# A change to a kernel

A Trainium2 kernel in Tile for eight cores. Each change is traced through the code before it is run; then its result is given, and at the end why.

## The inputs

From the reference program:

~~~python
D_MODEL = 2048
BATCH = 1
SEQ = 512
DEPTH = 1
MIX_WIDTH = D_MODEL
DIFF_WIDTH = MIX_WIDTH // 2
MLA_WIDTH = MIX_WIDTH - DIFF_WIDTH
DH_DIFF = 64
DV_DIFF = 2 * DH_DIFF
H_DIFF = DIFF_WIDTH // DV_DIFF
QK_NOPE = 128
QK_ROPE = 64
QK_HEAD = QK_NOPE + QK_ROPE
V_MLA = 128
H_MLA = MLA_WIDTH // V_MLA
Q_LORA = 512
KV_LORA = 256
ROPE_THETA = 10000.0
D_FF = ((8 * D_MODEL + 3 * 256 - 1) // (3 * 256)) * 256
REL_BUCKETS = 32
REL_MAX_DIST = 128
Q_BLOCK = 128
EPS = 1e-6
Q_DIFF_COLS = H_DIFF * 2 * DH_DIFF
K_DIFF_COLS = H_DIFF * 2 * DH_DIFF
V_DIFF_COLS = H_DIFF * DV_DIFF
IN_COLS = Q_DIFF_COLS + K_DIFF_COLS + V_DIFF_COLS + Q_LORA + KV_LORA + QK_ROPE
kernel_name = "hybrid_diffattn_mla_adaln_encoder"
_drawn_inputs = setup_float32
def setup_float32(seed: int = 0) -> dict:
    key = jax.random.key(0)
    ks = jax.random.split(key, 24)
    f32 = jnp.float32
    L = DEPTH
    def w(k, shape, fan_in, scale=1.0):
        return jax.random.normal(k, shape, f32) * (scale * fan_in ** -0.5)
    def gain(k, shape):
        return 1.0 + 0.02 * jax.random.normal(k, shape, f32)
    return {
        "x": jax.random.normal(ks[0], (BATCH, SEQ, D_MODEL), f32),
        "c": jax.random.normal(ks[1], (BATCH, D_MODEL), f32),
        "rel_bias": 0.5 * jax.random.normal(ks[2], (REL_BUCKETS, H_DIFF), f32),
        "w_ada": w(ks[3], (L, D_MODEL, 6 * D_MODEL), D_MODEL, 0.5),
        "b_ada": 0.1 * jax.random.normal(ks[4], (L, 6 * D_MODEL), f32),
        "g_norm1": gain(ks[5], (L, D_MODEL)),
        "w_in": w(ks[6], (L, D_MODEL, IN_COLS), D_MODEL),
        "g_q_diff": gain(ks[7], (L, DH_DIFF)),
        "g_k_diff": gain(ks[8], (L, DH_DIFF)),
        "lambda_vecs": 0.1 * jax.random.normal(ks[9], (L, 4, DH_DIFF), f32),
        "g_subln": gain(ks[10], (L, DV_DIFF)),
        "g_q_a": gain(ks[11], (L, Q_LORA)),
        "w_q_b": w(ks[12], (L, Q_LORA, H_MLA * QK_HEAD), Q_LORA),
        "g_kv_a": gain(ks[13], (L, KV_LORA)),
        "w_kv_b": w(ks[14], (L, KV_LORA, H_MLA * (QK_NOPE + V_MLA)), KV_LORA),
        "g_q_mla": gain(ks[15], (L, QK_HEAD)),
        "g_k_mla": gain(ks[16], (L, QK_HEAD)),
        "w_out": w(ks[17], (L, MIX_WIDTH, D_MODEL), MIX_WIDTH),
        "g_norm2": gain(ks[18], (L, D_MODEL)),
        "w_gate": w(ks[19], (L, D_MODEL, D_FF), D_MODEL),
        "w_up": w(ks[20], (L, D_MODEL, D_FF), D_MODEL),
        "w_down": w(ks[21], (L, D_FF, D_MODEL), D_FF),
    }
def setup_float32(seed=0):
    import zlib
    import numpy as np
    out = dict(_drawn_inputs(seed))
    spreads = {}
    factors = {'rel_bias': 3.503,
     'g_norm1': 8.0,
     'g_q_diff': 8.0,
     'g_k_diff': 8.0,
     'lambda_vecs': 8.0,
     'g_subln': 24.239,
     'g_q_a': 8.0,
     'w_q_b': 3.462,
     'g_kv_a': 8.0,
     'g_q_mla': 8.0,
     'g_k_mla': 8.0,
     'g_norm2': 8.0}
    for name, (base, spread) in spreads.items():
        noise = np.random.default_rng([zlib.crc32(name.encode()), seed]).standard_normal(out[name].shape)
        drawn = base * np.exp(spread * noise) if base else spread * noise
        out[name] = __import__('jax').numpy.asarray(drawn.astype(out[name].dtype))
    for name, factor in factors.items():
        out[name] = (out[name] * factor).astype(out[name].dtype)
    return out
def setup_inputs():
    return {k: jnp.asarray(v).astype(jnp.bfloat16) for k, v in setup_float32(0).items()}
~~~

## The kernel

This version passes the check below. Parts that the changes do not touch are left out, as marked.

~~~python
import math
import numpy as np
import ml_dtypes
from concourse import mybir
import concourse.bass as bass
from concourse.expressions import smin
AF = mybir.ActivationFunctionType
ALU = mybir.AluOpType
AX = mybir.AxisListType
BF = mybir.dt.bfloat16
F32 = mybir.dt.float32
FH = mybir.dt.float16
G = [list(range(8))]
EPS = 1e-6
S, D, FF = 512, 2048, 5632
FC = FF // 8
BUCKET_STEPS = [1, 2, 3, 4, 5, 6, 7, 8, 12, 16, 23, 32, 46, 64, 91]
SYNC = mybir.DependencyInfo(mybir.DependencyClass.Sync, mybir.DependencyReason.DATA)
def input_shard_spec():
    e8 = ("core_a", "core_b", "hbm")
    return {
        "rel_bias": (None, e8),
# ... lines 23 to 31 left out
def _consts():
    bf = ml_dtypes.bfloat16
    p = np.arange(128)
    ident = np.eye(128)
    blk = (p[:, None] // 64 == p[None, :] // 64).astype(np.float64)
    ones = np.ones((128, 128))
    perm = np.zeros((128, 128))
    for m in range(64):
        perm[64 + m, m] = 1.0
        perm[64 + (m + 32) % 64, 64 + m] = 1.0
    dup = (p[:, None] % 64 == p[None, :] % 64).astype(np.float64)
    flip = np.eye(128)[::-1]
    cb = np.concatenate([ident, blk, ones, perm, dup, flip], axis=1).astype(bf)
    rel = np.arange(1024) - 511
    buck = sum((np.abs(rel) >= t).astype(np.int64) for t in BUCKET_STEPS) + np.where(rel > 0, 16, 0)
    onehot = -(np.arange(32)[:, None] == buck[None, :]).astype(np.float64)
    inv = (1.0 / (10000.0 ** (np.arange(0, 64, 2, dtype=np.float32) / np.float32(64)))).astype(np.float32)
    ang = inv[:, None] * np.arange(S, dtype=np.float32)[None, :]
    c, s = np.cos(ang), np.sin(ang)
    cs = np.concatenate([c, c, -s, s], axis=0).astype(np.float32)
    return cb, onehot.astype(bf), cs
def kernel(tc, ins, outs):
    nc = tc.nc
    out = outs[0]
    cb_np, oh_np, cs_np = _consts()
    d_cb = nc.inline_tensor(cb_np, name="k_cb")
    d_oh = nc.inline_tensor(oh_np, name="k_oh")
    d_cs = nc.inline_tensor(cs_np, name="k_cs")
    d_f = nc.dram_tensor("k_f", [1, 1024], BF)
    KB = 1024
    from contextlib import ExitStack
    es = ExitStack()
    big = es.enter_context(tc.sbuf_pool(name="big", bufs=1))
    per = es.enter_context(tc.sbuf_pool(name="per", bufs=1))
    psum = es.enter_context(tc.psum_pool(name="psum", bufs=8))
    def B(shape, dt, off, name):
        return big.tile(shape, dt, name=name, offset=off)
    def P(shape, dt, name):
        return per.tile(shape, dt, name=name)
    def PS(shape, name, dt=F32):
        return psum.tile(shape, dt, name=name, tag="b")
    lat_g = B([128, 8, 512], FH, 0, "lat_g")
    at_gd = B([128, 8, 512], BF, 8 * KB, "at_gd")
    at_gm = [B([128, 8, 256], BF, (16 + 4 * h) * KB, f"at_gm{h}") for h in range(2)]
    A0 = 80 * KB
    x_sb = B([128, 4, 2048], BF, A0, "x_sb")
    hT = B([128, 16, 512], FH, A0 + 16 * KB, "hT")
    wl = B([128, 16, 128], BF, A0 + 32 * KB, "wl")
    wq = B([128, 16, 128], BF, A0 + 36 * KB, "wq")
    wk = B([128, 16, 128], BF, A0 + 40 * KB, "wk")
    wv = B([128, 16, 128], BF, A0 + 44 * KB, "wv")
    ada_off = [A0 + 48 * KB, A0 + 56 * KB, A0 + 64 * KB, 72 * KB]
    cb = P([128, 768], BF, "cb")
    ident, blk, ones, perm, dup, flip = [cb[:, i * 128:(i + 1) * 128] for i in range(6)]
    cs = P([128, 512], F32, "cs")
    identH = P([128, 128], FH, "identH")
    identF = P([128, 128], F32, "identF")
    onesF = P([128, 128], F32, "onesF")
    colA = P([128, 32], F32, "colA")
    colB = P([128, 13], F32, "colB")
    AB = P([128, 2], F32, "AB")
    Ag = P([128, 8, 2], F32, "Ag")
    B1g = P([128, 8, 2], FH, "B1g")
    B2 = P([128, 2], F32, "B2")
    B2g = P([128, 8, 2], F32, "B2g")
    A2 = P([128, 2], F32, "A2")
    gt1 = P([128, 2], F32, "gt1")
# ... lines 99 to 103 left out
    nlam = P([128, 1], F32, "nlam")
    mega = es.enter_context(ExitStack())
    att = mega.enter_context(tc.sbuf_pool(name="att", bufs=1))
    def T(shape, dt, name, tag=None, bufs=None):
        return att.tile(shape, dt, name=name, tag=tag or name, bufs=bufs)
    rot = {}
    def RT(shape, dt, name, base, size, n):
        c = rot.get(name, 0)
        rot[name] = c + 1
        return B(shape, dt, base + size * (c % n), f"{name}_{c}")
    dma_hist = []
    depth = [4]
    def paced(out_, in_):
        d = nc.sync.dma_start(out=out_, in_=in_)
        if len(dma_hist) >= depth[0]:
            tc.add_manual_dep(d.ins, dma_hist[-depth[0]].ins.name, SYNC, reason="pace")
        dma_hist.append(d)
        return d
    def load(out_, in_):
        nc.sync.dma_start(out=out_, in_=in_)
    smalls = []
    ET = mybir.EngineType
    order = es.enter_context(ExitStack())
    order.enter_context(tc.manual_schedule(engines={ET.SP}))
    CE = {ET.PE, ET.Activation, ET.DVE}
    front = ExitStack()
    front.enter_context(tc.manual_schedule(engines=CE))
    nc.scalar.add_instruction(mybir.InstLoadActFuncSet(name=nc.get_next_instruction_name(), act_func_set_id=6, ins=[], outs=[]))
# ... lines 132 to 138 left out
        dma_hist.append(nc.sync.dma_start(out=x_sb[:, t, :], in_=ins["x"][0, t * 128:(t + 1) * 128, :]))
# ... lines 140 to 144 left out
    def load_ada(m, slot, parts=4):
        tl = B([128, 16, 256], BF, ada_off[slot], f"ada{m}")
        ada[m] = tl
        n = 16 // parts
        for h in range(parts):
            if smalls:
                load(*smalls.pop(0))
            paced(tl[:, h * n:(h + 1) * n, :],
                  mod0[h * n * 128:(h + 1) * n * 128, bass.ds(pid * 256 + m * 2048, 256)].rearrange("(t p) c -> p t c", p=128))
    def load_win(tl, base, hs=(0, 4, 8, 12)):
        for h in hs:
            if smalls:
                load(*smalls.pop(0))
            paced(tl[:, h:h + 4, :], win[h * 128:(h + 4) * 128, bass.ds(base, 128)].rearrange("(t p) c -> p t c", p=128))
    wqb = T([128, 4, 192], FH, "wqb")
    wqs = T([128, 4, 128], FH, "wqs")
    wkv = T([128, 2, 256], FH, "wkv")
# ... lines 162 to 171 left out
    def small(out_, in_):
        smalls.append((out_, in_))
# ... lines 174 to 188 left out
    nc.gpsimd.memset(onesF[:], 1.0)
    def rsqrt(dst, src, scale, post=0.0, eps=EPS):
        nc.scalar.activation(dst, src, AF.Ln, scale=scale, bias=eps)
        nc.scalar.activation(dst, dst, AF.Exp, scale=-0.5, bias=post)
    ss = T([128, 4], F32, "ss")
    rs = T([128, 4], F32, "rs")
    def sumsq(eng, t, c0, c1, dst):
        jk = B([128, c1 - c0], BF, 24 * KB + 4 * KB * t + 2 * c0, f"junk{t}_{c0}")
        src = x_sb[:, t, c0:c1]
        if eng == 0:
            nc.scalar.activation(jk[:], src, AF.Square, accum_out=dst)
        else:
            nc.vector.tensor_tensor_reduce(out=jk[:], in0=src, in1=src, scale=1.0, scalar=0.0,
                                           op0=ALU.mult, op1=ALU.add, accum_out=dst)
# ... lines 203 to 216 left out
    def trans(t):
        for h in range(2):
            pt = PS([128, 8, 128], f"pt{t}{h}", BF)
            pts[t, h] = pt
            for k in range(8):
                kk = h * 8 + k
                nc.tensor.transpose(pt[:, k, :], x_sb[:, t, kk * 128:(kk + 1) * 128], ident)
    def ev(t):
        for h in range(2):
            dst = hB[:, h * 8:(h + 1) * 8, t * 128:(t + 1) * 128]
            if h == 0:
                nc.scalar.copy(dst, pts[t, h][:])
            else:
                nc.vector.tensor_copy(dst, pts[t, h][:])
# ... lines 231 to 246 left out
    def matvec(m):
        pm = PS([128, 2], f"pm{m}")
        for j in range(2):
            for k in range(16):
                i_ = nc.tensor.matmul(pm[:, j:j + 1], ada[m][:, k, j * 128:(j + 1) * 128], cT[:, k:k + 1], start=k == 0, stop=k == 15)
                if mv_hook:
                    mv_hook[0](i_)
        return pm
    def modcol(m, dst):
        nc.vector.tensor_tensor(out=dst, in0=matvec(m)[:], in1=bcol(m), op=ALU.add)
    b1g = T([128, 2], F32, "b1g")
    def modscale(m, g, dst):
        nc.vector.scalar_tensor_tensor(out=b1g[:], in0=bcol(m), scalar=1.0, in1=g, op0=ALU.add, op1=ALU.mult)
        pm = matvec(m)
        nc.vector.tensor_tensor(out=dst, in0=pm[:], in1=g, op=ALU.mult)
        nc.vector.tensor_tensor(out=dst, in0=dst, in1=b1g[:], op=ALU.add)
# ... lines 263 to 278 left out
    load(lam_in[:], ins["lambda_vecs"].rearrange("o a b -> o (a b)").to_broadcast([128, 256]))
    paced(wkv[:].bitcast(BF), ins["w_kv_b"][0].rearrange("(t p) c -> p t c", p=128))
    wqb_ld = paced(wqb[:].bitcast(BF), ins["w_q_b"][0].rearrange("(t p) c -> p t c", p=128))
    paced(cs[:], d_cs[:, :])
    load_win(wv, pid * 128 + 2048)
    paced(xsl[:], ins["x"][0, :, bass.ds(pid * 256, 256)].rearrange("(t p) c -> p t c", p=128))
    load_ada(4, 2)
    b2b = P([128, 8, 2], FH, "b2b")
    xA = P([128, 2, 512], F32, "xA")
    gA = P([128, 2], F32, "gA")
    wmh = []
    def fw(f, k):
        if f == 10:
            return wmh[0][:, k, :]
        i = f // 2
        if i < 2:
            return wgu[f % 2, 0][:, k, i * 128:(i + 1) * 128]
        return wgu[f % 2, 1][:, k, (i - 2) * 128:(i - 1) * 128]
    pbf_ = []
    def ffn_bias(f):
        if not pbf_:
            pbf_.append(PS([128, 11], "pbf"))
        for k in range(16):
            nc.tensor.matmul(pbf_[0][:, f:f + 1], fw(f, k), b2b[:, k // 2, k % 2:k % 2 + 1], start=k == 0, stop=k == 15)
    wgu = {}
    rg = dict(replica_groups=G)
    def fill(n):
        p = PS([128, 512], "fill")
        for _ in range(n):
            nc.tensor.matmul(p[:], ident, cb[:, 0:512], start=True, stop=True)
    with tc.collective(shared_outs=[Ag[:], B1g[:], lat_g[:], at_gd[:], at_gm[0][:], at_gm[1][:], B2g[:]], sems=7, **rg) as cc:
        def gather(sem, dst, src, pat="R p f -> S p R f"):
            n = cc.remote_dma_broadcast_einops(dst, src, remote_sem=cc.sems[sem], repeat=pat)
            cc.wait_inc(cc.sems[sem], n, acquire=[dst])
        gather(0, Ag[:], AB[:, 0:2])
        prs_ = PS([128, 512], "prs")
        def rs_row(t):
            dr = T([128, 128], FH, "dr", bufs=4)
            nc.vector.tensor_scalar(out=dr[:], in0=ident, scalar1=rs[:, t:t + 1], scalar2=None, op0=ALU.mult)
            drs.append(dr)
        drs = []
        B1 = T([128, 2], FH, "B1")
        for k in range(16):
            if k in (8, 12):
                rs_row((k - 8) // 2)
                rs_row((k - 8) // 2 + 1)
            nc.vector.tensor_scalar(out=hT[:, k, :], in0=hB[:, k, :], scalar1=Ag[:, k // 2, k % 2:k % 2 + 1], scalar2=None, op0=ALU.mult)
        def proj(w, p, k0, k1):
            for k in range(k0, k1):
                nc.tensor.matmul(p[:], w[:, k, :], hT[:, k, :], start=k == 0, stop=k == 15)
# ... lines 329 to 339 left out
        bsb = T([128, 4], F32, "bsb")
        def unscale(p, name):
            t_ = T([128, 512], F32, "un_" + name, tag="un", bufs=2)
            nc.vector.tensor_tensor(out=t_[:], in0=p[:], in1=rsb[:], op=ALU.mult)
            return t_
        def bias(w, i):
            pb_ = PS([128, 1], f"pb{i}")
            for k in range(16):
                nc.tensor.matmul(pb_[:], w[:, k, :], B1g[:, k // 2, k % 2:k % 2 + 1], start=k == 0, stop=k == 15)
            nc.vector.tensor_copy(bsb[:, i:i + 1], pb_[:])
            return bsb[:, i:i + 1]
        def rstd_act(p, n):
            r = RT([128, 512], F32, "rbc", A0, 2 * KB, 3)
            rsqrt(r[:], p[:], 1.0 / n, eps=epsb[:])
            return r
        def square(p, b, name):
            sq = T([128, 512], BF, "sq_" + name, tag="sq", bufs=3)
            nc.scalar.activation(sq[:], p[:], AF.Square, bias=b)
            return sq
        def stat(sq, m):
            pst = PS([128, 512], "pst")
            nc.tensor.matmul(pst[:], m, sq[:], start=True, stop=True)
            return pst
# ... lines 363 to 366 left out
        lat = T([128, 512], FH, "lat")
# ... lines 368 to 373 left out
        def lam():
            for n in range(2):
                lj = T([128, 64], F32, "lj", bufs=2)
                nc.vector.tensor_tensor_reduce(out=lj[:], in0=lam_in[:, n * 128:n * 128 + 64], in1=lam_in[:, n * 128 + 64:n * 128 + 128],
                                               scale=1.0, scalar=0.0, op0=ALU.mult, op1=ALU.add, accum_out=ls[:, n:n + 1])
            nc.scalar.activation(ls[:], ls[:], AF.Exp)
        def lam2():
            nc.vector.tensor_tensor(out=nlam[:], in0=ls[:, 1:2], in1=ls[:, 0:1], op=ALU.subtract)
            nc.vector.tensor_scalar(out=nlam[:], in0=nlam[:], scalar1=0.2, scalar2=None, op0=ALU.subtract)
        pb = PS([128, 13], "pb", BF)
        nc.tensor.transpose(pb[:], rowsB[:], ident[0:13, 0:13])
        cpe = T([128, 2], BF, "cpe")
        cdf = T([128, 2], BF, "cdf")
        nc.scalar.copy(colB[:], pb[:])
        nc.scalar.copy(cpe[:], pb[:, 7:10:2])
        nc.scalar.copy(cdf[:], pb[:, 10:12])
        pe2 = PS([128, 4], "pe2")
        nc.tensor.matmul(pe2[:, 0:2], perm, cpe[:], start=True, stop=True)
        nc.tensor.matmul(pe2[:, 2:4], dup, cdf[:], start=True, stop=True)
        nc.vector.tensor_copy(colB[:, 7:10:2], pe2[:, 0:2])
        nc.vector.tensor_copy(colB[:, 10:12], pe2[:, 2:4])
        gqk, csub = T([128, 1], F32, "gqk"), T([128, 1], F32, "csub")
        nc.vector.tensor_tensor(out=gqk[:], in0=colB[:, 10:11], in1=colB[:, 11:12], op=ALU.mult)
        nc.vector.tensor_scalar(out=gqk[:], in0=gqk[:], scalar1=-0.125, scalar2=None, op0=ALU.mult)
        nc.vector.tensor_scalar(out=csub[:], in0=colB[:, 12:13], scalar1=0.8, scalar2=None, op0=ALU.mult)
        nc.vector.tensor_scalar(out=colB[:, 6:8], in0=colB[:, 6:8], scalar1=2.0 ** -6, scalar2=None, op0=ALU.mult)
        rk_ = rstd_act(stat(sqk_, blk), 64)
        kT = T([128, 512], FH, "kT")
        nc.vector.scalar_tensor_tensor(out=kT[:], in0=tk[:], scalar=bk, in1=rk_[:], op0=ALU.add, op1=ALU.mult)
        nc.vector.tensor_scalar(out=kT[:], in0=kT[:], scalar1=gqk[:], scalar2=None, op0=ALU.mult)
        proj(wq, pq, 6, 14)
        tb = T([128, 896], BF, "tb")
        for h in range(2):
            pf = PS([128, 448], f"pg{h}")
            nc.tensor.matmul(pf[:], flip, tfl[:, h * 448:(h + 1) * 448], start=True, stop=True)
            nc.scalar.copy(tb[:, h * 448:(h + 1) * 448], pf[:])
        proj(wq, pq, 14, 16)
        load_ada(2, 0)
        load_ada(3, 1)
# ... lines 413 to 422 left out
        sqv = B([128, 2, 512], BF, A0 + 10 * KB, "sqv")
        sqc = B([128, 4, 512], BF, A0 + 6 * KB, "sqc")
        kn = B([128, 512], FH, A0 + 34 * KB, "kn")
        kr = B([128, 512], FH, A0 + 35 * KB, "kr")
        qn = B([128, 512], FH, A0 + 32 * KB, "qn")
        qp = B([128, 512], FH, A0 + 33 * KB, "qp")
        knT = B([128, 512], FH, A0 + 72 * KB, "knT")
        kpT = B([128, 512], FH, A0 + 73 * KB, "kpT")
        vm = B([128, 4, 128], BF, A0 + 75 * KB, "vm")
        sqn = B([128, 512], BF, A0 + 12 * KB, "sqn")
        sqp = B([64, 512], BF, A0 + 13 * KB, "sqp")
        sqk = B([128, 512], BF, A0 + 14 * KB, "sqk")
        sqkp = B([64, 512], BF, A0 + 15 * KB, "sqkp")
        qT = T([128, 512], FH, "qT")
        vd = T([128, 4, 128], BF, "vd")
        u1 = T([128, 4], F32, "u1")
        rq = T([128, 4], F32, "rq")
        rvp = T([128, 4], F32, "rvp")
        def probs():
            c = rot.get("pr", 0)
            rot["pr"] = c + 1
            c %= 9
            return B([128, 512], BF, A0 + (36 + c) * KB if c < 5 else (68 + c - 5) * KB, f"pr{rot['pr']}")
        dst_ = {}
        def dlog(i):
            sm = T([128, 2], F32, "smd", bufs=3)
            pls, prs = [], []
            for c in range(2):
                pl_ = PS([128, 512], "plg")
                r0 = c * 64
                nc.tensor.matmul(pl_[:], qT[r0:r0 + 64, i * 128:(i + 1) * 128], kT[r0:r0 + 64, :], start=True, stop=True)
                pls.append(pl_)
            for c in range(2):
                nm = T([128, 1], F32, "nm", bufs=4)
                o0 = 384 - 128 * i
                nc.vector.tensor_tensor_reduce(out=pls[c][:], in0=pls[c][:], in1=tb[:, o0:o0 + 512], scale=1.0, scalar=3.0e38,
                                               op0=ALU.add, op1=ALU.min, accum_out=nm[:])
                pr = probs()
                nc.scalar.activation(pr[:], pls[c][:], AF.Exp, scale=-1.0, bias=nm[:], accum_out=sm[:, c:c + 1])
                prs.append(pr)
            dst_[i] = (prs, sm)
        def ddiag(i):
            prs, sm = dst_[i]
            rc = T([128, 2], F32, "rcd", bufs=3)
            nc.vector.reciprocal(rc[:], sm[:])
            dgs = [T([128, 128], BF, "dg", bufs=10) for _ in range(2)]
            nc.vector.tensor_scalar(out=dgs[0][:], in0=ident, scalar1=rc[:, 0:1], scalar2=None, op0=ALU.mult)
            nc.vector.tensor_scalar(out=dgs[1][:], in0=ident, scalar1=rc[:, 1:2], scalar2=nlam[:], op0=ALU.mult, op1=ALU.mult)
            dst_[i] = list(zip(prs, dgs))
        def att_t(i, parts, po, v, eng):
            n_ = rot.get("aT", 0)
            rot["aT"] = n_ + 1
            if n_ % 4 < 3:
                aT = B([128, 4, 128], BF, A0 + (41 + n_ % 4) * KB, f"aT{n_}")
            else:
                aT = T([128, 4, 128], BF, "aTx")
            pT = PS([128, 4, 128], "pT")
            c0 = i * 128 % po.shape[-1]
            for kt in range(4):
                for n, (pr, dg) in enumerate(parts):
                    nc.tensor.matmul(pT[:, kt, :], pr[:, kt * 128:(kt + 1) * 128], dg[:],
                                     start=n == 0, stop=n == len(parts) - 1)
            if eng:
                nc.scalar.copy(aT[:], pT[:])
            else:
                nc.vector.tensor_copy(aT[:], pT[:])
            def pv_():
                for kt in range(4):
                    nc.tensor.matmul(po[:, c0:c0 + 128], v[:, kt, :], aT[:, kt, :], start=kt == 0, stop=kt == 3)
            return pv_
        sm_ = {}
        def mlog(i, wait=False):
            sl = slice(i * 128, (i + 1) * 128)
            pl_ = PS([128, 512], "plg")
            nc.tensor.matmul(pl_[:], qn[:, sl], knT[:], start=True, stop=False)
            nc.tensor.matmul(pl_[:], qp[:, sl], kpT[:], start=False, stop=True)
            nm = T([128, 1], F32, "nm", bufs=4)
            nc.vector.tensor_reduce(out=nm[:], in_=pl_[:], axis=AX.X, op=ALU.max, negate=True)
            nc.vector.tensor_tensor(out=nm[:], in0=nm[:], in1=rq[:, i:i + 1], op=ALU.mult)
            def ex():
                pr = probs()
                sm = T([128, 1], F32, "smm", bufs=4)
                nc.scalar.activation(pr[:], pl_[:], AF.Exp, scale=rq[:, i:i + 1], bias=nm[:], accum_out=sm[:])
                sm_[i] = (pr, sm)
            return ex if wait else ex()
        def mdiag(i):
            pr, sm = sm_[i]
            rc = T([128, 1], F32, "rcm", bufs=2)
            nc.vector.reciprocal(rc[:], sm[:])
            dg = T([128, 128], BF, "dg", bufs=10)
            nc.vector.tensor_scalar(out=dg[:], in0=ident, scalar1=rc[:], scalar2=None, op0=ALU.mult)
            sm_[i] = [(pr, dg)]
        nc.gpsimd.tensor_tensor(out=sqc[:], in0=lat_g[:, 0:4, :], in1=lat_g[:, 0:4, :], op=ALU.mult)
        nc.gpsimd.tensor_tensor(out=sqc[:, 0:2, :], in0=sqc[:, 0:2, :], in1=sqc[:, 2:4, :], op=ALU.add)
        nc.gpsimd.tensor_tensor(out=sqc[:, 0, :], in0=sqc[:, 0, :], in1=sqc[:, 1, :], op=ALU.add)
        nc.vector.tensor_tensor(out=sqv[:], in0=lat_g[:, 4:6, :], in1=lat_g[:, 4:6, :], op=ALU.mult)
        bq = bias(wq, 2)
        fill(3)
        tq = unscale(pq, "q")
        sqq_ = square(tq, bq, "q")
        lam()
        pst2 = PS([128, 512], "pst")
        for k in range(2):
            nc.tensor.matmul(pst2[:], ones, sqv[:, k, :], start=k == 0, stop=k == 1)
        pkp = PS([128, 512], "pkp")
        nc.tensor.matmul(pkp[:], perm, lat_g[:, 6, :], start=True, stop=True)
        for k in range(2):
            nc.vector.tensor_scalar(out=wkv[:, k, :], in0=wkv[:, k, :].bitcast(BF), scalar1=colB[:, 4 + k:5 + k], scalar2=None, op0=ALU.mult)
        fill(1)
        psq = stat(sqq_, blk)
        pzk = PS([128, 512], "pzk")
        for k in range(2):
            nc.tensor.matmul(pzk[:], wkv[:, k, 0:128], lat_g[:, 4 + k, :], start=k == 0, stop=k == 1)
        rq_ = rstd_act(psq, 64)
        for k in range(4):
            nc.vector.tensor_scalar(out=wqb[:, k, :], in0=wqb[:, k, :].bitcast(BF), scalar1=colB[:, k:k + 1], scalar2=None, op0=ALU.mult)
        nc.vector.tensor_copy(wqs[:, :, 0:64], wqb[:, :, 128:192])
        nc.vector.tensor_copy(wqs[:, :, 64:96], wqb[:, :, 160:192])
        nc.vector.tensor_copy(wqs[:, :, 96:128], wqb[:, :, 128:160])
        lam2()
        nc.vector.scalar_tensor_tensor(out=kr[:], in0=pkp[:], scalar=colB[:, 9:10], in1=cs[:], op0=ALU.mult, op1=ALU.mult)
        r1 = rstd_act(pst2, 256)
        pz = [PS([128, 512], "pzn"), PS([128, 512], "pzp")]
        for k in range(4):
            nc.tensor.matmul(pz[0][:], wqb[:, k, 0:128], lat_g[:, k, :], start=k == 0, stop=k == 3)
        nc.vector.scalar_tensor_tensor(out=qT[:], in0=tq[:], scalar=bq, in1=rq_[:], op0=ALU.add, op1=ALU.mult)
        nc.scalar.activation(sqkp[:], pkp[0:64, :], AF.Square)
        nc.vector.tensor_tensor(out=kn[:], in0=pzk[:], in1=r1[:], op=ALU.mult)
        nc.vector.tensor_tensor(out=sqk[:], in0=kn[:], in1=kn[:], op=ALU.mult)
        dlog(0)
        for k in range(4):
            nc.tensor.matmul(pz[1][:], wqs[:, k, :], lat_g[:, k, :], start=k == 0, stop=k == 3)
        pst3 = PS([128, 512], "pst")
        nc.tensor.matmul(pst3[:], ones, sqk[:], start=True, stop=False)
        nc.tensor.matmul(pst3[:], ones[0:64, :], sqkp[:], start=False, stop=True)
        nc.scalar.activation(sqn[:], pz[0][:], AF.Square)
        nc.scalar.mul(qn[:], pz[0][:], colB[:, 6:7])
        dlog(1)
        rk = rstd_act(pst3, 192)
        nc.vector.scalar_tensor_tensor(out=qp[:], in0=pz[1][:], scalar=colB[:, 7:8], in1=cs[:], op0=ALU.mult, op1=ALU.mult)
        nc.scalar.activation(sqp[:], pz[1][0:64, :], AF.Square)
        ddiag(0)
        pkd = PS([128, 512], "pkd")
        nc.tensor.matmul(pkd[:], dup, kr[:], start=True, stop=True)
        pv = PS([128, 512], "pv")
        dlog(2)
        proj(wv, pv, 0, 4)
        nc.vector.scalar_tensor_tensor(out=knT[:], in0=kn[:], scalar=colB[:, 8:9], in1=rk[:], op0=ALU.mult, op1=ALU.mult)
        nc.vector.tensor_tensor(out=kpT[:], in0=pkd[:], in1=rk[:], op=ALU.mult)
        dlog(3)
        ddiag(1)
        proj(wv, pv, 4, 8)
        pss = PS([128, 3, 4], "pss")
        o1 = ones[:, 0:1]
        for i in range(4):
            sl = slice(i * 128, (i + 1) * 128)
            nc.tensor.matmul(pss[:, 0, i:i + 1], sqn[:, sl], o1, start=True, stop=False)
            nc.tensor.matmul(pss[:, 0, i:i + 1], sqp[:, sl], ones[0:64, 0:1], start=False, stop=True)
            nc.tensor.matmul(pss[:, 1, i:i + 1], sqc[:, 0, sl], o1, start=True, stop=True)
            for k in range(2):
                nc.tensor.matmul(pss[:, 2, i:i + 1], sqv[:, k, sl], o1, start=k == 0, stop=k == 1)
        nc.vector.tensor_scalar(out=u1[:], in0=pss[:, 1, :], scalar1=192.0 * EPS / 512.0, scalar2=192.0 * EPS * EPS, op0=ALU.mult, op1=ALU.add)
        nc.vector.tensor_tensor(out=u1[:], in0=pss[:, 0, :], in1=u1[:], op=ALU.add)
        nc.scalar.activation(rq[:], u1[:], AF.Ln, scale=2.0 ** -12)
        nc.scalar.activation(rq[:], rq[:], AF.Exp, scale=-0.5)
        rsqrt(rvp[:], pss[:, 2, :], 1.0 / 256, eps=epsb[:])
        mlog(0)
        ddiag(2)
        po = PS([128, 512], "po")
        pv0 = att_t(0, dst_[0], po, vd, 0)
        proj(wv, pv, 8, 12)
        mlog(1)
        pv1 = att_t(1, dst_[1], po, vd, 1)
        proj(wv, pv, 12, 16)
        bv = bias(wv, 3)
        vT = T([128, 512], BF, "vT", tag="lat", bufs=1)
        tv = unscale(pv, "v")
        nc.scalar.activation(vT[:], tv[:], AF.Identity, bias=bv)
        ddiag(3)
        mdiag(0)
        pv2 = att_t(2, dst_[2], po, vd, 0)
        modcol(3, B2[:])
        gather(4, B2g[:], B2[:])
        modscale(4, colA[:, 30:32], A2[:])
        px = []
        for j in range(2):
            px.append(PS([128, 4, 128], f"px{j}", BF))
            for t in range(4):
                nc.tensor.transpose(px[j][:, t, :], xsl[:, t, j * 128:(j + 1) * 128], ident)
        pvt = PS([128, 4, 128], "pvt", BF)
        for i in range(4):
            nc.tensor.transpose(pvt[:, i, :], vT[:, i * 128:(i + 1) * 128], ident)
        nc.scalar.copy(vd[:], pvt[:])
        pv3 = att_t(3, dst_[3], po, vd, 0)
        mdiag(1)
        pv0()
        pv1()
        pv2()
        pv3()
        sqo = square(po, 0.0, "o")
        ex2 = mlog(2, True)
        pso = stat(sqo, ones)
        ro = rstd_act(pso, 128)
        ex2()
        pvm = PS([128, 4, 128], "pvm")
        for i in range(4):
            for k in range(2):
                nc.tensor.matmul(pvm[:, i, :], lat_g[:, 4 + k, i * 128:(i + 1) * 128], wkv[:, k, 128:256], start=k == 0, stop=k == 1)
        for i in range(4):
            nc.vector.tensor_scalar(out=vm[:, i, :], in0=pvm[:, i, :], scalar1=rvp[:, i:i + 1], scalar2=None, op0=ALU.mult)
        od = T([128, 512], BF, "od", tag="lat", bufs=1)
        nc.vector.scalar_tensor_tensor(out=od[:], in0=po[:], scalar=csub[:], in1=ro[:], op0=ALU.mult, op1=ALU.mult)
        gather(2, at_gd[:], od[:])
        nc.vector.tensor_copy(b2b[:], B2g[:])
        mlog(3)
        pom = [PS([128, 256], f"pom{h}") for h in range(2)]
        om = B([128, 512], BF, A0 + 74 * KB, "om")
        pv0 = att_t(0, sm_[0], pom[0], vm, 1)
        pv1 = att_t(1, sm_[1], pom[0], vm, 0)
        fill(3)
        pm2 = matvec(2)
        ffn_bias(0)
        mdiag(2)
        pv2 = att_t(2, sm_[2], pom[1], vm, 0)
        pv0()
        pv1()
        nc.scalar.copy(om[:, 0:256], pom[0][:])
        gather(3, at_gm[0][:], om[:, 0:256])
        fill(2)
        mdiag(3)
        pv3 = att_t(3, sm_[3], pom[1], vm, 0)
        pv2()
        fill(1)
        pv3()
        fill(1)
        nc.scalar.copy(om[:, 256:512], pom[1][:])
        gather(6, at_gm[1][:], om[:, 256:512])
        nc.vector.tensor_tensor(out=gt1[:], in0=pm2[:], in1=bcol(2), op=ALU.add)
        nc.vector.tensor_tensor(out=gA[:], in0=gt1[:], in1=A2[:], op=ALU.mult)
        for j in range(2):
            nc.scalar.copy(xTs[:, j, :], px[j][:].rearrange("p a b -> p (a b)"))
            nc.vector.tensor_scalar(out=xA[:, j, :], in0=px[j][:].rearrange("p a b -> p (a b)"), scalar1=A2[:, j:j + 1], scalar2=None, op0=ALU.mult)
        pw = [[PS([128, 256], f"pw{j}{sh}") for sh in range(2)] for j in range(2)]
        def wout(j, sh, half):
            for h in range(8):
                src = at_gm[sh][:, h, :] if half else at_gd[:, h, sh * 256:(sh + 1) * 256]
                nc.tensor.matmul(pw[j][sh][:], wo[:, 8 * half + h, j * 128:(j + 1) * 128], src, start=half == 0 and h == 0, stop=half == 1 and h == 7)
        for j, sh, half in ((0, 0, 0), (1, 0, 0), (0, 1, 0), (0, 0, 1), (1, 0, 1), (1, 1, 0), (0, 1, 1), (1, 1, 1)):
            wout(j, sh, half)
    dgf = [P([128, 128], F32, f"dgf{j}") for j in range(2)]
    def gt2_col():
        modcol(5, gt2[:])
        for j in range(2):
            nc.vector.tensor_scalar(out=dgf[j][:], in0=identF[:], scalar1=gt2[:, j:j + 1], scalar2=None, op0=ALU.mult)
    def gt2_bc():
        pgb = PS([128, 256], "pgb")
        for j in range(2):
            nc.tensor.matmul(pgb[:, j * 128:(j + 1) * 128], onesF[:], dgf[j][:], start=True, stop=True)
        nc.scalar.copy(gbc[:], pgb[:])
    mega.close()
    wdp = es.enter_context(tc.sbuf_pool(name="wdp", bufs=1, reuse_waits="tile"))
    wd = wdp.tile([128, 8, 5, 256], BF, name="wd")
    wdm = wdp.tile([128, 8, 256], BF, name="wdm")
# ... lines 686 to 690 left out
    FO = dict(gt=(0, 2, 2), sil=(4, 2, 2), R2=(8, 2, 1), ut=(10, 2, 2), actl=(14, 1, 5), u=(0, 0.5, 4),
              st=(4, 1, 1), actm=(72, 1, 1), xr=(19, 4, 1), o1=(77, 1, 2), ob=(79, 0.5, 2))
    def F(shape, dt, name, tag=None, bufs=None):
        o, n, b = FO[tag or name]
        return RT(shape, dt, tag or name, int(o * KB), int(n * KB), b)
    with tc.collective(shared_outs=[t[:] for t in act_g + [actm_g] + u_g + out_g + [st_g]], sems=15, **rg) as cc:
        def gather(sem, dst, src, pat="R p f -> S p R f"):
            n = cc.remote_dma_broadcast_einops(dst, src, remote_sem=cc.sems[sem], repeat=pat)
            cc.wait_inc(cc.sems[sem], n, acquire=[dst])
# ... lines 700 to 715 left out
        def make_r2():
            p = PS([128, 512], "pr2")
            nc.tensor.matmul(p[:], ones[0:8, :], st_g[:], start=True, stop=True)
            rsqrt(R2[:], p[:], 1.0 / D, eps=epsb[:])
        actl = [F([128, 512], BF, f"actl{j}", tag="actl") for j in range(5)]
        actm = F([128, 256], BF, "actm")
        def mm(p, f, j):
            for r in range(8):
                nc.tensor.matmul(p[:].rearrange("p (h s) -> p h s", h=2), fw(f, 2 * r + j), u_g[j][:, :, r, :],
                                 start=(r == 0 and j == 0), stop=(r == 7 and j == 1))
        def mmh(p, f, j, h):
            for r in range(8):
                nc.tensor.matmul(p[:, h * 256:(h + 1) * 256], fw(f, 2 * r + j), u_g[j][:, h, r, :],
                                 start=(r == 0 and j == 0), stop=(r == 7 and j == 1))
        def evac(pg, pu, i):
            gt = F([128, 512], F32, "gt", bufs=2)
            sl_ = F([128, 512], F32, "sil", bufs=2)
            ut = F([128, 512], F32, "ut", bufs=2)
            nc.vector.tensor_tensor(out=gt[:], in0=pg[:], in1=R2[:], op=ALU.mult)
            nc.scalar.activation(sl_[:], gt[:], AF.Silu, bias=biasg[:, 2 * i:2 * i + 1])
            nc.vector.tensor_tensor(out=ut[:], in0=pu[:], in1=R2[:], op=ALU.mult)
            nc.vector.scalar_tensor_tensor(out=actl[i][:], in0=ut[:], scalar=biasg[:, 2 * i + 1:2 * i + 2], in1=sl_[:],
                                           op0=ALU.add, op1=ALU.mult)
            gather(3 + i, act_g[i][:], actl[i][:])
        for f in range(1, 4):
            ffn_bias(f)
        xr = F([128, 4, 256], F32, "xr")
        def xrow(t):
            px = PS([128, 256], f"pxr{t}")
            for j in range(2):
                nc.tensor.transpose(px[:, j * 128:(j + 1) * 128], x1T[:, j, t * 128:(t + 1) * 128], identF[:])
            nc.scalar.copy(xr[:, t, :], px[:])
        xrow(0)
        xrow(1)
# ... lines 750 to 753 left out
        for j in range(2):
            nc.tensor.matmul(pst[:], ones[:, 0:1], x2[j][:], start=j == 0, stop=j == 1)
        st = F([1, 512], BF, "st")
        trig = nc.vector.tensor_copy(st[:], pst[:])
        for f in range(4):
            mmh(pf_[f], f, 1, 0)
            ffn_bias((4, 6, 8, 5)[f])
        n0 = len(dma_hist)
        load_ada(5, 3)
# ... lines 763 to 767 left out
        for d in dma_hist[n0:n0 + 3]:
            tc.add_manual_dep(d.ins, trig.ins.name, SYNC, reason="pace")
        gather(2, st_g[:], st[:], "R p f -> S (R p) f")
        make_r2()
        nc.scalar.add_instruction(mybir.InstLoadActFuncSet(name=nc.get_next_instruction_name(), act_func_set_id=18, ins=[], outs=[]))
        for j in range(2):
            for f in range(4):
                mmh(pf_[f], f, j, 1)
                if j == 0:
                    if f < 3:
                        ffn_bias((7, 9, 10)[f])
                    else:
                        nc.vector.tensor_copy(biasg[:], pbf_[0][:])
                elif f < 2:
                    xrow(2 + f)
        evac(pf_[0], pf_[1], 0)
        evac(pf_[2], pf_[3], 1)
        for i in range(2, 5):
            ps_ = [PS([128, 512], f"pf{2 * i}"), PS([128, 512], f"pf{2 * i + 1}")]
            for j in range(2):
                mm(ps_[0], 2 * i, j)
            if i == 2:
                gt2_col()
# ... lines 791 to 796 left out
        for j in range(2):
            mm(pmx, 10, j)
        gt = F([128, 512], F32, "gt", bufs=2)
        sl_ = F([128, 512], F32, "sil", bufs=2)
        nc.vector.tensor_tensor(out=gt[:], in0=pmx[:], in1=R2[:], op=ALU.mult)
        nc.scalar.activation(sl_[64:128, :], gt[0:64, :], AF.Silu, bias=biasg[0:64, 10:11])
        tiles = lambda t_: t_[64:128, :].rearrange("p (a b s) -> p b a s", a=2, b=2)
        for h in range(2):
            nc.vector.scalar_tensor_tensor(out=actm[h * 64:(h + 1) * 64, :].rearrange("p (a s) -> p a s", a=2), in0=tiles(gt)[:, h],
                                           scalar=biasg[64:128, 10:11], in1=tiles(sl_)[:, h], op0=ALU.add, op1=ALU.mult)
        gather(8, actm_g[:], actm[:])
        pd = [PS([128, 256], f"pd{t}") for t in range(4)]
        def down(t, js, first, last):
            for j in js:
                for r in range(8):
                    nc.tensor.matmul(pd[t][:], act_g[j][:, r, t * 128:(t + 1) * 128], wd[:, r, j, :],
                                     start=first and j == js[0] and r == 0, stop=last and j == js[-1] and r == 7)
        def down_mixed(a, first):
            for r in range(8):
                for h in range(2):
                    nc.tensor.matmul(pd[2 * a + h][:], actm_g[h * 64:(h + 1) * 64, r, a * 128:(a + 1) * 128], wdm[h * 64:(h + 1) * 64, r, :],
                                     start=first and r == 0, stop=False)
# ... lines 819 to 836 left out
~~~

## The check

Each version is built for the chip and then run in the instruction-level simulator with its race detector on. The run must end, and the outputs must be finite and agree with the reference within bounds. A version can fail by a data race, a semaphore race, a deadlock, NaN or inf, wrong values, a read of memory that it has not written, or a refusal by the build. The simulator fills memory that was never written with NaN and refuses most reads of bytes that still belong to an earlier tile. Tile gives a tile its slot at its first write; tiles of one tag take their slots in the order in which the code first writes them, while other ready work may be reordered; a deadlock over slots is found when the kernel is built.

## Change 1, to the kernel above

~~~diff
--- before.py
+++ after.py
@@ -63,13 +63,20 @@
     es = ExitStack()
     big = es.enter_context(tc.sbuf_pool(name="big", bufs=1))
     per = es.enter_context(tc.sbuf_pool(name="per", bufs=1))
-    psum = es.enter_context(tc.psum_pool(name="psum", bufs=8))
+    psum = es.enter_context(tc.psum_pool(name="psum", bufs=1))
     def B(shape, dt, off, name):
         return big.tile(shape, dt, name=name, offset=off)
     def P(shape, dt, name):
         return per.tile(shape, dt, name=name)
-    def PS(shape, name, dt=F32):
-        return psum.tile(shape, dt, name=name, tag="b")
+    ring, held = [0], {}
+    def PS(shape, name, dt=F32, hold=False):
+        while ring[0] in held.values():
+            ring[0] = (ring[0] + 1) % 8
+        b = ring[0]
+        ring[0] = (b + 1) % 8
+        if hold:
+            held[name] = b
+        return psum.tile(shape, dt, name=name, tag=f"b{b}")
     lat_g = B([128, 8, 512], FH, 0, "lat_g")
     at_gd = B([128, 8, 512], BF, 8 * KB, "at_gd")
     at_gm = [B([128, 8, 256], BF, (16 + 4 * h) * KB, f"at_gm{h}") for h in range(2)]
@@ -396,7 +403,8 @@
         nc.vector.tensor_tensor(out=gqk[:], in0=colB[:, 10:11], in1=colB[:, 11:12], op=ALU.mult)
         nc.vector.tensor_scalar(out=gqk[:], in0=gqk[:], scalar1=-0.125, scalar2=None, op0=ALU.mult)
         nc.vector.tensor_scalar(out=csub[:], in0=colB[:, 12:13], scalar1=0.8, scalar2=None, op0=ALU.mult)
-        nc.vector.tensor_scalar(out=colB[:, 6:8], in0=colB[:, 6:8], scalar1=2.0 ** -6, scalar2=None, op0=ALU.mult)
+        nc.vector.tensor_scalar(out=colB[:, 7:8], in0=colB[:, 7:8], scalar1=2.0 ** -6, scalar2=None, op0=ALU.mult)
+        nc.vector.tensor_tensor(out=colB[:, 8:9], in0=colB[:, 6:7], in1=colB[:, 8:9], op=ALU.mult)
         rk_ = rstd_act(stat(sqk_, blk), 64)
         kT = T([128, 512], FH, "kT")
         nc.vector.scalar_tensor_tensor(out=kT[:], in0=tk[:], scalar=bk, in1=rk_[:], op0=ALU.add, op1=ALU.mult)
@@ -432,7 +440,7 @@
         sqn = B([128, 512], BF, A0 + 12 * KB, "sqn")
         sqp = B([64, 512], BF, A0 + 13 * KB, "sqp")
         sqk = B([128, 512], BF, A0 + 14 * KB, "sqk")
-        sqkp = B([64, 512], BF, A0 + 15 * KB, "sqkp")
+        sqkp = B([128, 512], BF, A0 + 15 * KB, "sqkp")
         qT = T([128, 512], FH, "qT")
         vd = T([128, 4, 128], BF, "vd")
         u1 = T([128, 4], F32, "u1")
@@ -512,9 +520,8 @@
             dg = T([128, 128], BF, "dg", bufs=10)
             nc.vector.tensor_scalar(out=dg[:], in0=ident, scalar1=rc[:], scalar2=None, op0=ALU.mult)
             sm_[i] = [(pr, dg)]
+        nc.gpsimd.tensor_tensor(out=sqkp[64:128, :], in0=lat_g[64:128, 6, :], in1=lat_g[64:128, 6, :], op=ALU.mult)
         nc.gpsimd.tensor_tensor(out=sqc[:], in0=lat_g[:, 0:4, :], in1=lat_g[:, 0:4, :], op=ALU.mult)
-        nc.gpsimd.tensor_tensor(out=sqc[:, 0:2, :], in0=sqc[:, 0:2, :], in1=sqc[:, 2:4, :], op=ALU.add)
-        nc.gpsimd.tensor_tensor(out=sqc[:, 0, :], in0=sqc[:, 0, :], in1=sqc[:, 1, :], op=ALU.add)
         nc.vector.tensor_tensor(out=sqv[:], in0=lat_g[:, 4:6, :], in1=lat_g[:, 4:6, :], op=ALU.mult)
         bq = bias(wq, 2)
         fill(3)
@@ -546,7 +553,8 @@
         for k in range(4):
             nc.tensor.matmul(pz[0][:], wqb[:, k, 0:128], lat_g[:, k, :], start=k == 0, stop=k == 3)
         nc.vector.scalar_tensor_tensor(out=qT[:], in0=tq[:], scalar=bq, in1=rq_[:], op0=ALU.add, op1=ALU.mult)
-        nc.scalar.activation(sqkp[:], pkp[0:64, :], AF.Square)
+        nc.scalar.mul(qn[:], pz[0][:], 2.0 ** -6)
+        nc.gpsimd.tensor_tensor(out=sqn[:], in0=qn[:], in1=qn[:], op=ALU.mult)
         nc.vector.tensor_tensor(out=kn[:], in0=pzk[:], in1=r1[:], op=ALU.mult)
         nc.vector.tensor_tensor(out=sqk[:], in0=kn[:], in1=kn[:], op=ALU.mult)
         dlog(0)
@@ -554,107 +562,109 @@
             nc.tensor.matmul(pz[1][:], wqs[:, k, :], lat_g[:, k, :], start=k == 0, stop=k == 3)
         pst3 = PS([128, 512], "pst")
         nc.tensor.matmul(pst3[:], ones, sqk[:], start=True, stop=False)
-        nc.tensor.matmul(pst3[:], ones[0:64, :], sqkp[:], start=False, stop=True)
-        nc.scalar.activation(sqn[:], pz[0][:], AF.Square)
-        nc.scalar.mul(qn[:], pz[0][:], colB[:, 6:7])
+        nc.tensor.matmul(pst3[:], ones[64:128, :], sqkp[64:128, :], start=False, stop=True)
         dlog(1)
         rk = rstd_act(pst3, 192)
         nc.vector.scalar_tensor_tensor(out=qp[:], in0=pz[1][:], scalar=colB[:, 7:8], in1=cs[:], op0=ALU.mult, op1=ALU.mult)
-        nc.scalar.activation(sqp[:], pz[1][0:64, :], AF.Square)
+        nc.scalar.activation(sqp[:], pz[1][0:64, :], AF.Square, scale=2.0 ** -6)
         ddiag(0)
         pkd = PS([128, 512], "pkd")
         nc.tensor.matmul(pkd[:], dup, kr[:], start=True, stop=True)
-        pv = PS([128, 512], "pv")
+        pv = PS([128, 4, 128], "pv", hold=True)
+        def vch(i):
+            for k in range(16):
+                nc.tensor.matmul(pv[:, i, :], hT[:, k, i * 128:(i + 1) * 128], wv[:, k, :], start=k == 0, stop=k == 15)
+        def vev(i):
+            nc.vector.tensor_scalar(out=vd[:, i, :], in0=pv[:, i, :], scalar1=rs[:, i:i + 1], scalar2=None, op0=ALU.mult)
+        vch(0)
         dlog(2)
-        proj(wv, pv, 0, 4)
+        vch(1)
         nc.vector.scalar_tensor_tensor(out=knT[:], in0=kn[:], scalar=colB[:, 8:9], in1=rk[:], op0=ALU.mult, op1=ALU.mult)
         nc.vector.tensor_tensor(out=kpT[:], in0=pkd[:], in1=rk[:], op=ALU.mult)
         dlog(3)
         ddiag(1)
-        proj(wv, pv, 4, 8)
-        pss = PS([128, 3, 4], "pss")
+        vch(2)
+        pss = PS([128, 4, 4], "pss")
         o1 = ones[:, 0:1]
         for i in range(4):
             sl = slice(i * 128, (i + 1) * 128)
             nc.tensor.matmul(pss[:, 0, i:i + 1], sqn[:, sl], o1, start=True, stop=False)
             nc.tensor.matmul(pss[:, 0, i:i + 1], sqp[:, sl], ones[0:64, 0:1], start=False, stop=True)
-            nc.tensor.matmul(pss[:, 1, i:i + 1], sqc[:, 0, sl], o1, start=True, stop=True)
+            for k in range(4):
+                nc.tensor.matmul(pss[:, 1, i:i + 1], sqc[:, k, sl], o1, start=k == 0, stop=k == 3)
             for k in range(2):
                 nc.tensor.matmul(pss[:, 2, i:i + 1], sqv[:, k, sl], o1, start=k == 0, stop=k == 1)
-        nc.vector.tensor_scalar(out=u1[:], in0=pss[:, 1, :], scalar1=192.0 * EPS / 512.0, scalar2=192.0 * EPS * EPS, op0=ALU.mult, op1=ALU.add)
+        for k in range(16):
+            nc.tensor.matmul(pss[:, 3, 0:1], wv[:, k, :], B1g[:, k // 2, k % 2:k % 2 + 1], start=k == 0, stop=k == 15)
+        nc.vector.tensor_scalar(out=u1[:], in0=pss[:, 1, :], scalar1=192.0 * EPS / 512.0 / 4096.0, scalar2=192.0 * EPS * EPS / 4096.0, op0=ALU.mult, op1=ALU.add)
         nc.vector.tensor_tensor(out=u1[:], in0=pss[:, 0, :], in1=u1[:], op=ALU.add)
-        nc.scalar.activation(rq[:], u1[:], AF.Ln, scale=2.0 ** -12)
+        nc.scalar.activation(rq[:], u1[:], AF.Ln)
         nc.scalar.activation(rq[:], rq[:], AF.Exp, scale=-0.5)
         rsqrt(rvp[:], pss[:, 2, :], 1.0 / 256, eps=epsb[:])
+        nc.vector.tensor_scalar(out=bsb[:, 2:3], in0=nlam[:], scalar1=1.0, scalar2=None, op0=ALU.add)
+        nc.vector.tensor_tensor(out=bsb[:, 3:4], in0=pss[:, 3, 0:1], in1=bsb[:, 2:3], op=ALU.mult)
+        bv = bsb[:, 3:4]
         mlog(0)
         ddiag(2)
-        po = PS([128, 512], "po")
+        vev(0)
+        vev(1)
+        po = PS([128, 512], "po", hold=True)
         pv0 = att_t(0, dst_[0], po, vd, 0)
-        proj(wv, pv, 8, 12)
+        vch(3)
         mlog(1)
+        vev(2)
         pv1 = att_t(1, dst_[1], po, vd, 1)
-        proj(wv, pv, 12, 16)
-        bv = bias(wv, 3)
-        vT = T([128, 512], BF, "vT", tag="lat", bufs=1)
-        tv = unscale(pv, "v")
-        nc.scalar.activation(vT[:], tv[:], AF.Identity, bias=bv)
+        vev(3)
+        held.pop("pv")
         ddiag(3)
         mdiag(0)
         pv2 = att_t(2, dst_[2], po, vd, 0)
+        mlog(2)
+        pv0()
+        pv3 = att_t(3, dst_[3], po, vd, 1)
+        mdiag(1)
+        pv1()
+        pv2()
+        pv3()
+        sqo = square(po, bv, "o")
+        pvm = PS([128, 4, 128], "pvm")
+        for i in range(4):
+            for k in range(2):
+                nc.tensor.matmul(pvm[:, i, :], lat_g[:, 4 + k, i * 128:(i + 1) * 128], wkv[:, k, 128:256], start=k == 0, stop=k == 1)
+        pso = stat(sqo, ones)
+        ro = rstd_act(pso, 128)
+        mlog(3)
+        for i in range(4):
+            nc.vector.tensor_scalar(out=vm[:, i, :], in0=pvm[:, i, :], scalar1=rvp[:, i:i + 1], scalar2=None, op0=ALU.mult)
+        od = T([128, 512], BF, "od", tag="lat", bufs=1)
+        odt = T([128, 512], F32, "odt", tag="un", bufs=2)
+        nc.vector.tensor_scalar(out=odt[:], in0=po[:], scalar1=bv, scalar2=csub[:], op0=ALU.add, op1=ALU.mult)
+        held.pop("po")
+        pom = [PS([128, 256], f"pom{h}") for h in range(2)]
+        om = B([128, 512], BF, A0 + 74 * KB, "om")
+        pv0 = att_t(0, sm_[0], pom[0], vm, 0)
+        nc.vector.tensor_tensor(out=od[:], in0=odt[:], in1=ro[:], op=ALU.mult)
+        gather(2, at_gd[:], od[:])
+        pv1 = att_t(1, sm_[1], pom[0], vm, 1)
         modcol(3, B2[:])
         gather(4, B2g[:], B2[:])
+        mdiag(2)
+        pv0()
+        pv1()
+        nc.scalar.copy(om[:, 0:256], pom[0][:])
+        gather(3, at_gm[0][:], om[:, 0:256])
+        pv2 = att_t(2, sm_[2], pom[1], vm, 0)
+        mdiag(3)
+        pv3 = att_t(3, sm_[3], pom[1], vm, 0)
         modscale(4, colA[:, 30:32], A2[:])
+        pv2()
+        pv3()
         px = []
         for j in range(2):
             px.append(PS([128, 4, 128], f"px{j}", BF))
             for t in range(4):
                 nc.tensor.transpose(px[j][:, t, :], xsl[:, t, j * 128:(j + 1) * 128], ident)
-        pvt = PS([128, 4, 128], "pvt", BF)
-        for i in range(4):
-            nc.tensor.transpose(pvt[:, i, :], vT[:, i * 128:(i + 1) * 128], ident)
-        nc.scalar.copy(vd[:], pvt[:])
-        pv3 = att_t(3, dst_[3], po, vd, 0)
-        mdiag(1)
-        pv0()
-        pv1()
-        pv2()
-        pv3()
-        sqo = square(po, 0.0, "o")
-        ex2 = mlog(2, True)
-        pso = stat(sqo, ones)
-        ro = rstd_act(pso, 128)
-        ex2()
-        pvm = PS([128, 4, 128], "pvm")
-        for i in range(4):
-            for k in range(2):
-                nc.tensor.matmul(pvm[:, i, :], lat_g[:, 4 + k, i * 128:(i + 1) * 128], wkv[:, k, 128:256], start=k == 0, stop=k == 1)
-        for i in range(4):
-            nc.vector.tensor_scalar(out=vm[:, i, :], in0=pvm[:, i, :], scalar1=rvp[:, i:i + 1], scalar2=None, op0=ALU.mult)
-        od = T([128, 512], BF, "od", tag="lat", bufs=1)
-        nc.vector.scalar_tensor_tensor(out=od[:], in0=po[:], scalar=csub[:], in1=ro[:], op0=ALU.mult, op1=ALU.mult)
-        gather(2, at_gd[:], od[:])
-        nc.vector.tensor_copy(b2b[:], B2g[:])
-        mlog(3)
-        pom = [PS([128, 256], f"pom{h}") for h in range(2)]
-        om = B([128, 512], BF, A0 + 74 * KB, "om")
-        pv0 = att_t(0, sm_[0], pom[0], vm, 1)
-        pv1 = att_t(1, sm_[1], pom[0], vm, 0)
-        fill(3)
         pm2 = matvec(2)
-        ffn_bias(0)
-        mdiag(2)
-        pv2 = att_t(2, sm_[2], pom[1], vm, 0)
-        pv0()
-        pv1()
-        nc.scalar.copy(om[:, 0:256], pom[0][:])
-        gather(3, at_gm[0][:], om[:, 0:256])
-        fill(2)
-        mdiag(3)
-        pv3 = att_t(3, sm_[3], pom[1], vm, 0)
-        pv2()
-        fill(1)
-        pv3()
-        fill(1)
         nc.scalar.copy(om[:, 256:512], pom[1][:])
         gather(6, at_gm[1][:], om[:, 256:512])
         nc.vector.tensor_tensor(out=gt1[:], in0=pm2[:], in1=bcol(2), op=ALU.add)
@@ -662,6 +672,7 @@
         for j in range(2):
             nc.scalar.copy(xTs[:, j, :], px[j][:].rearrange("p a b -> p (a b)"))
             nc.vector.tensor_scalar(out=xA[:, j, :], in0=px[j][:].rearrange("p a b -> p (a b)"), scalar1=A2[:, j:j + 1], scalar2=None, op0=ALU.mult)
+        nc.vector.tensor_copy(b2b[:], B2g[:])
         pw = [[PS([128, 256], f"pw{j}{sh}") for sh in range(2)] for j in range(2)]
         def wout(j, sh, half):
             for h in range(8):
@@ -737,7 +748,7 @@
             nc.vector.scalar_tensor_tensor(out=actl[i][:], in0=ut[:], scalar=biasg[:, 2 * i + 1:2 * i + 2], in1=sl_[:],
                                            op0=ALU.add, op1=ALU.mult)
             gather(3 + i, act_g[i][:], actl[i][:])
-        for f in range(1, 4):
+        for f in range(4):
             ffn_bias(f)
         xr = F([128, 4, 256], F32, "xr")
         def xrow(t):
~~~

### Trace

**1. The hunks.**
- PSUM pool: `bufs=8` with one tag "b" becomes `bufs=1` with eight tags `b0..b7`, dealt by `ring`, with `held` names skipped.
- `colB`: column 6 is no longer scaled; column 8 becomes column 6 times column 8; column 7 keeps 2^-6.
- `sqkp` grows from 64 to 128 partitions and is filled in rows 64:128 by GpSimd from `lat_g`.
- The two GpSimd adds over `sqc` go away; `pss` sums four `sqc` rows instead.
- `qn` is written earlier with 2^-6; `sqn` is made by GpSimd from `qn`.
- `sqp` gains a scale, and `u1` and `rq` lose a factor of 4096.
- `pv` becomes [128,4,128] with tokens on partitions; `vch`, `vev` replace `proj`, `vT` and the transposes.
- The V bias moves into `sqo` and `odt`, using `bsb` columns 2 and 3.
- Attention order, gathers 2, 4, 3, 6, `px`, `pm2` and the `b2b` copy are rearranged; the four late `fill` calls and `ffn_bias(0)` leave this phase.
- `ffn_bias(0)` joins the later loop.

**2. Ring through the attention phase.** A tile now gets a fixed bank, so each allocation must find the previous tenant's readers free to run. Call the bank of `pst2` 0.
- `pkp` 1, fill 2, `psq` 3, `pzk` 4, `pzn` 5, `pzp` 6.
- `dlog(0)` takes 7 and 0. Bank 0 held `pst2`, read by `r1` before.
- `pst3` takes 1. Its tenant `pkp` is read by `kr`, written earlier; the ACT read of `pkp` is gone.
- `dlog(1)` 2, 3. `pkd` 4, after `kn` read `pzk`. `pv` 5 (held), after `qn` read `pzn`.
- `dlog(2)` 6, 7. `pzp` in 6 is read by `qp` and `sqp`, both issued before.
- `dlog(3)` 0, 1; `pss` 2; `mlog(0)` 3; `po` 4 (held).

Every waited-on reader precedes the new writer in code order, so this stretch has no cycle.

**3. Ring, second half.** After `po`, ring is 5, which is held, so `pT` takes 6.
- `mlog(1)` 7, `pT` 0, then `held.pop("pv")`, `pT` 1.
- `mlog(2)` 2: `pss`, whose readers are `u1`, `rvp` and `bsb`, all earlier.
- `pT` 3; then 4 is held, so `pvm` 5, after `vev(3)`.
- `pso` 6, `mlog(3)` 7, `held.pop("po")`, `pom` 0 and 1, `pT` 2 and 3.
- `pm3` 4: `po` was read by `square` and `odt` already.
- `pT` 5 and 6, `pm4` 7, `px0` 0 after the first `om` copy.
- `px1` 1 while `pom[1]` still awaits `nc.scalar.copy(om[:, 256:512], pom[1][:])`, a line below.

Does that block? The copy needs only `pv2()` and `pv3()`, issued before `px`; it does not need `px1` or `pm2`. PE pauses, ACT copies, PE goes on. `pm2` is 2 and `pw` is 3 to 6.

**4. `pq`, opened before.** After the printed `pb` come `pb`, `pe2`, `pst`, `pg0`, `pg1`, `pb2`, fill: seven allocations before `unscale(pq, "q")`. With nothing dealt between `pq` and `pb`, no tile lands on its bank. The allocation of `pq` is in left-out lines, so this cannot be completed.

**5. `pbf` in the later phase.** It lives from `ffn_bias(0)` to `nc.vector.tensor_copy(biasg[:], pbf_[0][:])`. Give it index 0: `pxr0` 1, `pxr1` 2, then left-out lines create at least `pst`, and perhaps the four `pf_`. If they do, `pf_` 3 to 6, `pst` 7, and `pr2` lands on 0, `pbf`'s bank.
Would that be a cycle? The `pr2` matmul would wait for the `biasg` copy, which needs `ffn_bias(7)`, 9 and 10; these do not read `R2`. They come after `make_r2()` in the code. If PE is still in manual order there, PE waits on itself; if ready work may be reordered, the bias matmuls run first. `front` is a separate stack whose closing is not printed. If instead the four `pf_` were dealt before `pbf`, `pr2` would land on `pf_[0]`, which is freed only by `evac` using `R2`, a real cycle. This stays an open risk, neither proved nor refuted.

**6. Is `sqkp` the same quantity?** `perm[64 + m, m] = 1.0` makes `pkp[0:64]` equal to `lat_g[64:128, 6]`. The squares match. `ones[64:128, :]` and `sqkp[64:128, :]` both start at partition 64. Rows 0:64 are never read, so their unwritten bytes do not matter. GpSimd has only SBUF operands here.

**7. Scales of the MLA scores.** Before: `qn` carried g6·2^-6 and `knT` g8. Now `qn` carries 2^-6 and `knT` g6·g8, the same product. `pe2` overwrites columns 7, 9, 10 and 11, never 6 or 8, and does so earlier.
For the norm, `sqn` is the square of the scaled `qn`, so 2^-12; `sqp` has scale 2^-6 inside Square, so 2^-12; both `u1` constants are divided by 4096; `Ln` drops its 2^-12. The result is the same `rq`. `knT` in fp16 is around 64 times a normalised key, far from overflow.

**8. `pss` groups.** The Trainium skill's PSUM page says a first matmul clears bits over the whole bank but leaves data. Each column's group closes before the next begins: `sqn` then `sqp`, four `sqc`, two `sqv`, and last 16 of `wv`. No open group loses its bits. The same holds for `pv`: `vch(0)`, 1, 2 and 3 each run k = 0..15 whole. `vev(0)` reading while `vch(3)` writes that bank is serialised by Tile's bank-level dependency.

**9. V path.** `vch(i)` gives tokens by dv; `rs[:, i:i + 1]` is the per-token factor, matching `rs_row(t)`. `vd` is [token, kt, dv] as `pv_` needs, and `pv0()` runs after `vev(3)`. `hT` at A0+16 to 32 KB is not overlapped by `qn` at 32 or `sqkp` at 15; `wv` at 44 to 48 lies above `aT` at 41 to 43.
Bias: the diagonals give weights summing to 1 + `nlam`, so adding `bv` = bias·(1 + `nlam`) per dv partition after attention is exact. `bsb[:, 2:3]` held `bq`; its readers `sqq_` and `qT` come earlier and the write-after-read is tracked. `od` = (po + bv)·csub·ro, as before.

**10. Rotating SBUF slots.** `probs` has nine: `mlog(1)` reuses slot 0 after `att_t(0)`, `mlog(2)` slot 1, `mlog(3)` slot 2 after `att_t(1)`. `dg` has ten; the eleventh, in `mdiag(2)`, follows `att_t(0)`. `aTx` is used at n=3 and n=7, after `pv3()`. `odt` in "un" follows `tq`, already consumed. No wait points forward.

**11. Gathers and `b2b`.** Semaphore indices 2, 4, 3 and 6 stay distinct, and each source is written before its gather. `b2b` is copied after gather 4, and its first reader is now `ffn_bias(0)` in the second block, after the copy.

**12. Weighing.** The arithmetic and buffer steps close. The riskiest new access is `pr2`'s write to a bank `pbf` may still own. Within the printed lines, independence of the bias matmuls from `R2` lets it resolve where PE work may move; a deadlock is the first fault to expect if it does not. The forecast is a pass with that reservation.

Verdict before the run: it passes the check (chance of passing: 60 in 100).

### Result

The version deadlocked.

~~~text
concourse.bass_interp.DeadlockException: Deadlock detected!
Tile pr2_1606 (needed by I-1607, InstMatmult from kernel.py::729) is waiting for a slot of tag 'b3' of pool 'psum' (bufs=1); all of that tag's slots are held by pbf_1378.
If the tiles on a line above must be live at the same time, raise bufs= for their tag or give some of them another tag.
Core 0, ins I-1608, InstActivation from kernel.py::198 deadlocked waiting for instruction I-1607, InstMatmult from kernel.py::729 to complete in instruction I-1608
Core 0, ins I-1609, InstActivation from kernel.py::199 deadlocked waiting for instruction I-1608, InstActivation from kernel.py::198 to complete in instruction I-1609
Core 0, ins I-1610, InstLoadActFuncSet from kernel.py::783 deadlocked waiting for instruction I-1609, InstActivation from kernel.py::199 to start in instruction I-1610
Core 0, ins I-1611, InstMatmult from kernel.py::739 deadlocked waiting for instruction I-1607, InstMatmult from kernel.py::729 to start in instruction I-1611
Core 0, ins I-1612, InstMatmult from kernel.py::739 deadlocked waiting for instruction I-1611, InstMatmult from kernel.py::739 to start in instruction I-1612
Core 0, ins I-1613, InstMatmult from kernel.py::739 deadlocked waiting for instruction I-1612, InstMatmult from kernel.py::739 to start in instruction I-1613
Core 0, ins I-1617, InstMatmult from kernel.py::739 deadlocked waiting for instruction I-1616, InstMatm
~~~

## Trying a fix

Step 5 found this: the message's `pbf_1378` holds 'b3' while `pr2_1606`, written by I-1607, waits for it. The repair must keep the ring off `pbf`'s bank until `biasg` is copied, then return that bank first, so `xrow(3)` avoids a live `pf_` bank.

~~~diff
--- before.py
+++ after.py
@@ -305,5 +305,5 @@
     def ffn_bias(f):
         if not pbf_:
-            pbf_.append(PS([128, 11], "pbf"))
+            pbf_.append(PS([128, 11], "pbf", hold=True))
         for k in range(16):
             nc.tensor.matmul(pbf_[0][:, f:f + 1], fw(f, k), b2b[:, k // 2, k % 2:k % 2 + 1], start=k == 0, stop=k == 15)
@@ -790,4 +790,5 @@
                     else:
                         nc.vector.tensor_copy(biasg[:], pbf_[0][:])
+                        ring[0] = held.pop("pbf")
                 elif f < 2:
                     xrow(2 + f)
~~~

With b3 held, `pr2` takes b4, whose `pxr0` was copied earlier. After the `biasg` copy, `xrow(2)` takes b3 and `xrow(3)` b4, after `rsqrt` read `pr2`; the next tiles take b5 and b6. The likely hidden allocations are four `pf_` and `pst`, which fit the message's b3. The remaining risk is an unseen long-lived tile, or a race or wrong value after this deadlock; a pass is more likely than not. Chance of passing: 77 in 100.

The patched version passed the check.

The passing run confirms that the deadlock is gone and bares no second fault; the patched version was not run on a chip. The patch cures the fault: `pbf` alone keeps its bank, and the rest of the change stays. "Then return that bank first" is not shown to be something a repair must do: in the printed lines `evac` does not read what `xrow(3)` makes. Which bank `xrow(3)` would otherwise meet was guessed from left-out lines.

## Why change 1 failed

What decides the case is the PE order, which step 5 left open. The message shows a PE matmul of `mmh` waiting for the `pr2` matmul to start, so the PE sequence is fixed there. By the printed code the last bias matmuls, and so the `biasg` copy that ends `pbf`'s life, come after `make_r2()`. The `pr2` matmul therefore waits for a copy that itself needs PE work queued behind that matmul.

In the earlier kernel, tag `b` with `bufs=8` let `pr2` take any free slot.

On a chip. The build stops while the instructions are being ordered, so no program exists and nothing reaches a chip.

The trace in hindsight. Step 5 found the exact pair and, on its first assumption about the left-out lines, the right distance. It then let the case go with "if ready work may be reordered, the bias matmuls run first", and step 12 forecast a pass on that. The check allows reordering in general, but nothing printed showed that PE was out of manual order at that point.

The printed code gave reason to doubt it, though no proof, since the closing of `front` is not printed: `CE` includes `ET.PE`, `manual_schedule(engines=CE)` is entered on `front`, and the loop hand-places `ffn_bias((7, 9, 10)[f])` among `mmh` calls after `make_r2()`. The change also marks `pv` and `po` with `hold=True`, while `pbf`, which the trace itself carried round the ring, had none until the patched version.

Step 5 began from an arbitrary index 0; the message gives `b3`, and the starting index does not change the distance. Its alternative, `pr2` on `pf_[0]`, is not what the message reports.

To carry over. When a shared pool of interchangeable PSUM slots becomes a ring of one-slot tags, count the deals from each long-lived tile's own deal to its last read. If the ring comes round, check whether the last read needs, through data or through the order of any engine, work that must follow the new tenant's first write.
